# A change to a kernel

A Trainium2 kernel in Tile. Each change is traced through the code before it is run; then its result is given, and at the end why.

## The inputs

From the reference program:

~~~python
D_MODEL = 1024
BATCH = 1
SEQ = 2048
DEPTH = 1
D_INNER = D_MODEL
HEAD_DIM = 64
N_HEADS = D_INNER // HEAD_DIM
N_MIXERS = 2
GRID_W = 64
NA_ROWS = 8
NA_COLS = 16
NA_QBLOCK = 16
NA_KBLOCK = NA_QBLOCK + NA_COLS
DIL_PAIRS = ((128, 1), (512, 4), (2048, 16))
N_DIL_GROUPS = len(DIL_PAIRS)
RMS_EPS = 1e-6
NEG_INF = -1e30
kernel_name = "hybrid_natten_dilated_encoder"
_drawn_inputs = setup_inputs
def setup_inputs(seed: int = 0) -> dict:
    key = jax.random.key(seed)
    ks = jax.random.split(key, 10)
    f32 = jnp.float32
    n_in_a = 4 * D_INNER
    n_in_b = (3 * N_DIL_GROUPS + 1) * D_INNER
    return {
        "x": jax.random.normal(ks[0], (BATCH, SEQ, D_MODEL), f32),
        "norm_0": 1.0 + 0.02 * jax.random.normal(ks[1], (D_MODEL,), f32),
        "w_in_0": jax.random.normal(ks[2], (D_MODEL, n_in_a), f32) * D_MODEL ** -0.5,
        "rpb_0": 0.02 * jax.random.normal(ks[3], (N_HEADS, 2 * NA_ROWS - 1, 2 * NA_COLS - 1), f32),
        "w_out_0": jax.random.normal(ks[4], (D_INNER, D_MODEL), f32) * D_INNER ** -0.5,
        "norm_1": 1.0 + 0.02 * jax.random.normal(ks[5], (D_MODEL,), f32),
        "w_in_1": jax.random.normal(ks[6], (D_MODEL, n_in_b), f32) * D_MODEL ** -0.5,
        "w_out_1": jax.random.normal(ks[7], (D_INNER, D_MODEL), f32) * D_INNER ** -0.5,
        "norm_f": 1.0 + 0.02 * jax.random.normal(ks[8], (D_MODEL,), f32),
    }
def setup_inputs(seed=0):
    import zlib
    import numpy as np
    out = dict(_drawn_inputs(seed))
    spreads = {}
    factors = {'norm_0': 8.0, 'rpb_0': 24.106, 'norm_f': 8.985}
    for name, (base, spread) in spreads.items():
        noise = np.random.default_rng([zlib.crc32(name.encode()), seed]).standard_normal(out[name].shape)
        drawn = base * np.exp(spread * noise) if base else spread * noise
        out[name] = __import__('jax').numpy.asarray(drawn.astype(out[name].dtype))
    for name, factor in factors.items():
        out[name] = (out[name] * factor).astype(out[name].dtype)
    return out
~~~

## The kernel

This version passes the check below. Parts that the changes do not touch are left out, as marked.

~~~python
from contextlib import ExitStack
import numpy as np
import concourse.bass as bass
import concourse.tile as tile
from concourse import mybir
from concourse._compat import with_exitstack
from concourse.masks import make_identity
F32 = mybir.dt.float32
F32R = mybir.dt.float32r
BF16 = mybir.dt.bfloat16
I32 = mybir.dt.int32
AF = mybir.ActivationFunctionType
OP = mybir.AluOpType
PSUM = bass.MemoryType.PSUM
DRAM = bass.MemoryType.DRAM
S, D, H, HD = 2048, 1024, 16, 64
ROWS, GW, KH, KW = 32, 64, 8, 16
NK = D // 128
NU = 4 * D // 256
NP = H // 2
# ... lines 21 to 26 left out
KEY_ROWS = [(0, 11), (4, 19), (12, 27), (20, 32)]
KEY_COLS = [(0, 24), (8, 40), (24, 56), (40, 64)]
ROW_TYPE = [0, 1, 1, 2]
# ... lines 30 to 33 left out
MASK_ALL = sum(sum(n) for n in MASK_N[:2])
LAST_ALL = sum(MASK_N[2])
KINDS = {"q": 0, "k": 4, "v": 8, "g": 12}
def mask_table():
    out = []
    for t, (u0, u1) in enumerate(TYPE_ROWS):
        T = (0, 1, 3)[t]
        for c, (v0, v1) in enumerate(TYPE_COLS):
            C = (0, 1, 3)[c]
            half, qr, col, strip, kr, kc = np.ogrid[:2, T * 8:T * 8 + 8, :8, :(v1 - v0) // 8, T * 8 + u0:T * 8 + u1, :8]
            qc = C * 16 + half * 8 + col
            kc = C * 16 + v0 + strip * 8 + kc
            rs = np.clip(qr - KH // 2, 0, ROWS - KH)
            cs = np.clip(qc - KW // 2, 0, GW - KW)
            ok = (kr >= rs) & (kr < rs + KH) & (kc >= cs) & (kc < cs + KW)
            out.append(np.where(ok, 0.0, NEG).astype(np.float32).reshape(128, -1))
    return np.concatenate(out, axis=1)
def strips(C):
    out = []
    for s in range(KEY_COLS[C][0] // 8, KEY_COLS[C][1] // 8):
        halves = [h for h in range(2) if abs(2 * C + h - s) <= 1]
        out.append((s, s - KEY_COLS[C][0] // 8, halves[0] * 64, len(halves) * 64))
    return out
@with_exitstack
def build(ctx, tc, x, xr, xt, wg, rpb, last, w_out, n0, nf, masks, out):
# ... lines 59 to 63 left out
    k_lo = [dram.tile([128, S], F32, name=f"k_lo{p}") for p in range(NP)]
    sgd = [dram.tile([128, S], F32, name=f"sgd{p}") for p in range(NP)]
    vd = [dram.tile([4, S, 128], F32, name=f"vd{u}") for u in range(2)]
    ogd = [dram.tile([128, 4, NP, 128], F32, name=f"ogd{T}") for T in range(4)]
    def pool(name, bufs):
        p = ctx.enter_context(tc.tile_pool(name=name, bufs=bufs))
        return lambda shape, dt, nm: p.tile(shape, dt, name=nm, tag=name)
    one = ctx.enter_context(tc.tile_pool(name="one", bufs=1))
    xs = pool("xs", 32)
# ... lines 73 to 79 stand in the diff
        if not vhalf:
            t = vp([128, 1024], dt, nm)
            vhalf.extend((t[:, :512], t[:, 512:]))
        return vhalf.pop(0)
# ... lines 84 to 92 stand in the diff
    tiny = ctx.enter_context(tc.tile_pool(name="tiny", bufs=6))
    banks = ctx.enter_context(tc.tile_pool(name="banks", bufs=8, space=PSUM))
    def bank(n, name):
        return banks.tile([128, n], F32, name=name, tag="bank")
    ident = one.tile([128, 128], F32, name="ident")
    make_identity(nc, ident)
    ones = one.tile([128, 128], F32, name="ones")
    nc.vector.memset(ones, 1.0)
    onesr = one.tile([128, 128], F32R, name="onesr")
# ... lines 102 to 104 left out
    accs = [one.tile([128, 512], F32, name=f"acc{i}") for i in range(2)]
    nc.sync.dma_start(g0, n0)
    def rsqrt(y, m, n):
        h = tiny.tile([128, 8], I32, name="h")[:, :n]
        a = tiny.tile([128, 8], F32, name="a")[:, :n]
        nc.vector.tensor_scalar(h, m.bitcast(I32), 1, None, op0=OP.arith_shift_right)
        nc.vector.tensor_scalar(y.bitcast(I32), h, -1, 0x5F3759DF, op0=OP.mult, op1=OP.add)
        for _ in range(3):
            nc.vector.tensor_tensor(a, y, y, OP.mult)
            nc.vector.scalar_tensor_tensor(a, a, -0.5, m, op0=OP.mult, op1=OP.mult)
            nc.vector.scalar_tensor_tensor(y, a, 1.5, y, op0=OP.add, op1=OP.mult)
    MK = []
    def load_masks():
        MK.append(mkp([128, MASK_ALL], BF16, "mk"))
# ... lines 119 to 123 left out
    def load_item(it):
# ... lines 125 to 129 left out
        elif kind == "w":
# ... lines 131 to 133 left out
    def use_item(it):
        kind, a, b = it
        state["event"] = clock[0]
        t = raws.pop(it)
# ... lines 138 to 140 left out
        elif kind == "w":
            u, ph = a
            if KINDS["v"] <= u < KINDS["g"]:
                t = t.rearrange("p (k c) -> p k c", c=256)
                a = u // 2 * 2, ph
# ... lines 146 to 148 left out
                s = slice(u % 2 * 256, u % 2 * 256 + 256)
# ... lines 150 to 153 left out
            nc.scalar.activation(h, t, AF.Copy)
            nc.vector.tensor_tensor(l, t, h.bitcast(F32), OP.subtract)
        else:
            h, l = xs([128, 512], F32R, "woh"), xs([128, 512], F32R, "wol")
            woh[a, b], wol[a, b] = h, l
            nc.scalar.activation(h, t, AF.Copy)
            nc.vector.tensor_tensor(l, t, h.bitcast(F32), OP.subtract)
    rows = {}
    def square(t, half, tile_):
        c = t // 4
        if c not in rows:
            rows[c] = tiny.tile([128, 8], F32, name="ss")
        i = 2 * (t % 4) + half
        nc.scalar.activation(tile_, tile_, AF.Square, accum_out=rows[c][:, i:i + 1])
    def stats(c):
        ss = rows.pop(c)
        m = tiny.tile([128, 8], F32, name="m")[:, :4]
        nc.vector.tensor_tensor(m, ss[:, 0:8:2], ss[:, 1:8:2], OP.add)
        nc.vector.tensor_scalar(m, m, 1.0 / D, EPS, op0=OP.mult, op1=OP.add)
        rsqrt(rt[:, 4 * c:4 * c + 4], m, 4)
    dgs = {}
    def diagonal(c):
        dg = ev([128, 512], F32, "dg")
        for i in range(4):
            nc.vector.tensor_scalar(dg[:, i * 128:(i + 1) * 128], ident, rt[:, 4 * c + i:4 * c + i + 1], None,
# ... lines 179 to 199 left out
    units_two = [(k, j) for j in range(2) for k in "kqg"]
# ... lines 201 to 203 left out
    for n, (k, j, ph, c) in enumerate(halves):
# ... lines 205 to 209 left out
    for n, (k, j, ph, c) in enumerate(halves):
# ... lines 211 to 237 left out
    quiet = [False]
    def consume(n, asked=False):
        for _ in range(n):
# ... lines 241 to 281 left out
    def give(kind, hp, c, t, bank_=False):
        while sum(e[1][0] in "kqg" for e in later) > 1:
# ... lines 284 to 286 left out
        to, at = (lambda o: lay(kind, o), of(kind, t)) if bank_ else (lambda o: o, t)
# ... lines 288 to 325 left out
        nc.scalar.activation(v, p, AF.Copy, scale=rt[:, t:t + 1] if t < 8 else 1.0)
# ... lines 327 to 333 left out
    def seven_products(us, c0, X1, also):
        seq = [(n, P) for n in range(len(us)) for P in order7]
        last = len(us) - 1
# ... lines 337 to 353 left out
        def product(n, P):
            if P in (1, 6, 5):
                B[n, P] = bank(512, "pp")
                for Q in {1: (2,), 6: (7, 4), 5: (3,)}[P]:
                    B[n, Q] = B[n, P]
            x, t = X1[uses[P][1]], F.pop((n, P))
            for k in range(4):
                c = slice(k * 128, k * 128 + 128)
                for m in range(3):
                    nc.tensor.matmul(B[n, P], t[:, int(m == 2), c], x[k][int(m == 1)],
                                     start=P in (1, 6, 5) and k == 0 and m == 0, stop=k == 3 and m == 2,
                                     skip_group_check=True)
                    due(1)
# ... lines 367 to 370 left out
        def add(n, i, P):
# ... lines 372 to 381 left out
        def ahead(i, lead=6):
            n, j = divmod(i, 7)
            if j == 5 and n + 2 <= last:
                for f in ("A21", "A22", "A11"):
                    load_w(n + 2, f)
            if j == 0 and n + 1 <= last:
# ... lines 388 to 392 left out
            if f and n + 1 <= last:
                sum_(n + 1, f)
        def run():
            then = []
            for i, (n, P) in enumerate(seq):
                product(n, P)
# ... lines 399 to 402 left out
                elif P == 6:
                    add(n, "2", 6)
                elif P == 2:
                    if c0 == 0:
                        evac(kind, 2 * j, c0, B[n, 2], then)
                    else:
                        then.append(lambda kind=kind, j=j, p=B[n, 2]: give(kind, 2 * j, c0, p, True))
                elif P == 7:
                    add(n, "3", 7)
                elif P == 5:
                    out_(n, 1, c0 + 1, 5, U[n, "3"], then)
                elif P == 4:
                    out_(n, 1, c0, 4, U[n, 1], then)
                elif P == 3:
# ... lines 417 to 420 left out
                also(n - last, i - 7 * n)
# ... lines 422 to 427 left out
    def load_x(c0, f, k, to):
        r, c = int(f[1]) - 1, int(f[2]) - 1 + c0
        nc.sync.dma_start(to, xt[(4 * r + k) * 128:(4 * r + k + 1) * 128, c * 512:(c + 1) * 512])
    def normed(f, c, k, t):
        nc.vector.scalar_tensor_tensor(t, t, gain(f, k), rb[c], op0=OP.mult, op1=OP.mult)
    def split_to(h, l, t, scale):
        if scale is None:
            nc.scalar.activation(h, t, AF.Copy)
            nc.vector.tensor_tensor(l, t, h.bitcast(F32), OP.subtract)
        else:
            nc.scalar.activation(h, t, AF.Copy, scale=scale)
            nc.vector.scalar_tensor_tensor(l, t, scale, h.bitcast(F32), op0=OP.mult, op1=OP.subtract)
    VR, W = {}, {}
    def load_v0(u, a, b, t=None, cols=slice(0, 512)):
        key = u, a, b
        if key not in VR:
            VR[key] = t or raw([128, 512], F32, "raw")
        o = 512 * b
        nc.sync.dma_start(VR[key][:, cols], wg[KINDS["v"] + 2 * u + a, :, o + cols.start:o + cols.stop])
    def split_v(u, a, b, ks=(0, 1)):
# ... lines 448 to 450 left out
        s, k = slice(a * 256, a * 256 + 256), slice(ks[0], ks[-1] + 1)
        h, l = W[u, b][0][:, k, s], W[u, b][1][:, k, s]
        nc.scalar.activation(h, t[:, k], AF.Copy)
        nc.vector.tensor_tensor(l, t[:, k], h.bitcast(F32), OP.subtract)
        if (a, ks[-1]) == (1, 1):
            for a in range(2):
                del VR[u, a, b]
    ps = {}
    def values_of(X1, u, ts, ks):
        for t in ts:
            if ks[0] == 0:
                ps[t] = bank(512, "pv")
        for k in ks:
            x = X1["B%d%d" % (k // 4 + 1, ts[0] // 4 % 2 + 1)][k % 4]
            h, l = W[u, k // 2][0][:, k % 2], W[u, k // 2][1][:, k % 2]
            for m, (a, b) in enumerate(((x[0], h), (x[0], l), (x[1], h))):
                for t in ts:
# ... lines 468 to 473 stand in the diff
    def stage_one():
        us = [("k", j) for j in range(4)] + [(k, j) for j in range(4) for k in "qg"]
        X1 = {f: [(xs([128, 512], F32R, "h"), xs([128, 512], F32R, "l")) for _ in range(4)]
# ... lines 477 to 493 stand in the diff
            for t, j in hs:
                rows_in[t, j] = mp([128, 512], F32, "row")
                nc.sync.dma_start(rows_in[t, j], xr[t * 128:t * 128 + 128, 512 * j:512 * j + 512])
        def square_rows(*hs):
            for t, j in hs:
                square(t, j, rows_in.pop((t, j)))
        def also(n, i):
            m = n + len(us) - 1
            if (m, i) == (4, 0):
                reorder_rstd(0)
                reorder_rstd(1)
            if m < 8 and i == 2:
                more_rows[m] = xp([128, 512], F32, "row"), xp([128, 512], F32, "row")
                for j in range(2):
                    nc.sync.dma_start(more_rows[m][j], xr[(8 + m) * 128:(9 + m) * 128, 512 * j:512 * j + 512])
            if m < 8 and i == 6:
                for j, t in enumerate(more_rows.pop(m)):
# ... lines 511 to 517 left out
            if (n, i) == (-3, 5):
                spot2 = mkp([128, 3, 512], F32, "spot")
                L2["x11"] = [spot2[:, k] for k in range(3)] + [lp([128, 512], F32, "land")]
                for k in range(4):
                    load_x(2, "x11", k, L2["x11"][k])
            if (n, i) == (-2, 2):
                L2["x21"] = [xp([128, 512], F32, "land") for _ in range(4)]
# ... lines 525 to 531 left out
            if n == 0:
                if i == 0:
                    for a, b in ((0, 0), (1, 0), (0, 1)):
                        load_v0(0, a, b)
                    X2["B11"] = [(xs([128, 512], F32R, "h"), xs([128, 512], F32R, "l")) for _ in range(4)]
                    for k in (0, 1):
                        split_to(*X2["B11"][k], L2["x11"][k], None)
                elif i == 1:
                    for a, b in ((1, 1), (0, 2), (1, 2)):
                        load_v0(0, a, b)
                    for k in (2, 3):
                        split_to(*X2["B11"][k], L2["x11"][k], None)
                    split_v(0, 0, 0)
                    split_v(0, 1, 0)
                elif i == 2:
                    X2["B21"] = [(xs([128, 512], F32R, "h"), xs([128, 512], F32R, "l")) for _ in range(4)]
                    split_v(0, 0, 1)
                elif i == 3:
                    split_v(0, 1, 1)
                    L2["x12"] = [vh([128, 512], F32, "land") for _ in range(4)]
                    for k in range(4):
                        load_x(2, "x12", k, L2["x12"][k])
                    for a in range(2):
                        load_v0(0, a, 3)
                elif i in (4, 5):
# ... lines 557 to 561 left out
        norms = {(-2, 3): ("x11", 0), (-2, 5): ("x11", 1), (-1, 0): ("x11", 2), (-1, 1): ("x11", 3),
                 (-1, 3): ("x21", 0), (-1, 4): ("x21", 1), (-1, 5): ("x21", 2), (-1, 6): ("x21", 3)}
        ahead, run = seven_products(us, 0, X1, also)
        load_v0(0, 0, 0, cols=slice(0, 256))
        load_v0(0, 1, 0, cols=slice(0, 256))
        load("x11", 0)
        load_v0(0, 0, 0, cols=slice(256, 512))
        load_v0(0, 1, 0, cols=slice(256, 512))
        load("x11", 1)
# ... lines 571 to 575 left out
        for k in range(4):
            load("x12", k)
# ... lines 578 to 581 left out
        for k in range(NK):
# ... lines 583 to 585 left out
            elif k == 1:
                split_v(0, 0, 0, (1,))
                split_v(0, 1, 0, (1,))
            elif k % 2 == 0:
# ... lines 590 to 592 left out
            split("B" + f[1:], land[f][k % 4], k % 4, f)
            values_of(X1, 0, (0, 1, 2, 3), (k,))
        for k in range(4):
            split("B12", land["x12"][k], k, "x12")
# ... lines 597 to 600 left out
        values_of(X1, 0, (4, 5), range(4))
        for k in range(4):
            split("B22", land["x22"][k], k, "x22")
        square_rows(*halves_of(0)[6:])
        load_rows(*halves_of(1)[:4])
        values_of(X1, 0, (4, 5), range(4, 8))
# ... lines 607 to 613 left out
        for b in range(4):
            values_of(X1, 0, (6, 7), (2 * b, 2 * b + 1))
# ... lines 616 to 625 left out
        for k in range(4):
            y = ev([128, 512], F32, "y")
            a, b, c = land["x11"][k], land["x12"][k], land["x22"][k]
            nc.scalar.activation(y, b, AF.Copy, scale=gain("x12", k))
            nc.vector.tensor_tensor(b, b, a, OP.subtract)
            nc.vector.scalar_tensor_tensor(c, c, gain("x22", k), y, op0=OP.mult, op1=OP.subtract)
            nc.vector.scalar_tensor_tensor(a, a, gain("x11", k), c, op0=OP.mult, op1=OP.add)
        for t in (6, 7):
            evac_v(0, t, ps[t])
        def tile_v(t, *do):
            values_of(X1, 1, (t,), range(NK))
            for f in do:
                f()
        def t4():
            for k in range(4):
                d = land["x21"][k]
                nc.vector.scalar_tensor_tensor(d, d, gain("x21", k), land["x11"][k], op0=OP.mult, op1=OP.subtract)
        def some(f, x, *ks):
            return lambda: [split(f, land[x][k], k) for k in ks]
        def slot(*is_):
            return lambda: [ahead(i, -1) for i in is_]
        def t1(*ks):
            return lambda: [split("T1", land["x12"][k], k, "x11") for k in ks]
        v = lambda t: lambda: evac_v(1, t, ps[t])
        tile_v(4, some("T2", "x11", 0, 1, 2, 3))
        tile_v(5, v(4), t4, slot(-9), some("T3", "x22", 0, 1))
        tile_v(6, v(5), some("T3", "x22", 2, 3), slot(-8, -7))
        tile_v(7, v(6), lambda: diagonal(0), some("T4", "x21", 0), slot(-6))
        tile_v(0, v(7), lambda: spread_rstd(0), some("T4", "x21", 1), lambda: diagonal(1))
        tile_v(1, v(0), lambda: spread_rstd(1), t1(0, 1, 2))
        tile_v(2, v(1), t1(3), some("T4", "x21", 2, 3))
        values_of(X1, 1, (3,), (0, 1))
        v(2)()
        ahead(-5)
        values_of(X1, 1, (3,), (2, 3))
        ahead(-4)
        ahead(-3)
        values_of(X1, 1, (3,), (4, 5))
        ahead(-2)
        values_of(X1, 1, (3,), (6, 7))
        ahead(-1)
        v(3)()
# ... lines 668 to 679 stand in the diff
                    load_ahead()
                    load_e(0, xp)[0]()
                elif i == 1:
                    load_e(0, xp)[1]()
                    load_masks()
                if i in (1, 2, 3, 4):
                    consume(1)
                if i == 5:
                    consume(2)
                if i in (4, 5):
                    bias(0, 0, i - 4)
                if i == 3:
                    for f in load_k(0, 0) + [load_q(0, 0)]:
                        f()
                if i == 5:
                    split_q(0, 0)
        ahead, run = seven_products(units_two, 2, X2, also)
        def pair(u, ts, *do):
            for b in range(4):
                values_of(X2, u, ts, (2 * b, 2 * b + 1))
# ... lines 700 to 703 left out
        def block(f, x, *ks):
            def g():
                if f not in X2:
                    X2[f] = [(xs([128, 512], F32R, "h"), xs([128, 512], F32R, "l")) for _ in range(4)]
# ... lines 708 to 715 left out
        def v(u, *ts):
            return lambda: [evac_v(u, t, ps[t]) for t in ts]
        def t123(*ks):
            def g():
                for k in ks:
                    a, b, c = x11[k], x12[k], x22[k]
                    nc.vector.tensor_tensor(c, c, b, OP.subtract)
                    nc.vector.tensor_tensor(b, b, a, OP.subtract)
                    nc.vector.tensor_tensor(a, a, c, OP.add)
            return g
        def t4(*ks):
            def g():
                for k in ks:
                    nc.vector.tensor_tensor(x21[k], x21[k], x11[k], OP.subtract)
            return g
# ... lines 731 to 737 stand in the diff
        def t1(*ks):
            def g():
                for k in ks:
                    split_to(*X2["B12"][k], x12[k], None)
                X2["T1"] = X2["B12"]
            return g
        pair(0, (8, 9), both(w(0, 3), lambda: spread_rstd(3)), both(lw(1, 0), block("B12", x12, 0, 1)), block("B12", x12, 2, 3),
             block("B22", x22, 0, 1))
        pair(0, (10, 11), both(v(0, 8, 9), block("B22", x22, 2, 3)), t123(0), t123(1), lw(1, 1))
        pair(0, (12, 13), v(0, 10, 11), t123(2), t123(3), both(t4(0, 1, 2, 3), lw(1, 2)))
        pair(0, (14, 15), both(v(0, 12, 13), w(1, 0)), both(w(1, 1), lw(1, 3)), w(1, 2), w(1, 3))
        pair(1, (12,), v(0, 14, 15), form("T2", x11, 0), form("T2", x11, 1))
        pair(1, (13,), both(v(1, 12), form("T2", x11, 2)), form("T2", x11, 3))
        pair(1, (14,), both(v(1, 13), form("T3", x22, 0)), form("T3", x22, 1))
        pair(1, (15,), both(v(1, 14), lambda: ahead(-9, -1)), form("T3", x22, 2), form("T3", x22, 3))
        pair(1, (8,), both(v(1, 15), lambda: ahead(-8, -1)), t1(0), t1(1), lambda: ahead(-7, -1))
        pair(1, (9,), both(v(1, 8), t1(2)), t1(3), lambda: ahead(-6, -1), form("T4", x21, 0))
        pair(1, (10,), both(v(1, 9), form("T4", x21, 1)), form("T4", x21, 2), form("T4", x21, 3))
# ... lines 756 to 763 left out
    def projections():
        for n, (kind, j, ph, c) in enumerate(halves):
            state["half"] = n
            w = (KINDS[kind] + j, ph)
# ... lines 768 to 783 left out
    KT, VT, QT, EM, SG, E = {}, {}, {}, {}, {}, {}
    LAST, stored_at = {}, {}
    order = [(p, 0) for p in range(NP)] + [(p, T) for p in range(NP) for T in (1, 2)] + [(p, 3) for p in range(NP)]
    pairs = [(p, T, (h, h + 1)) for p, T in order for h in (0, 2)]
    N = len(pairs)
    lastp = {T: p for p, T in order}
    def slot(T, p):
        return 7 if p == lastp[T] else p - (p > lastp[T])
    def width(C):
        return KEY_COLS[C][1] - KEY_COLS[C][0]
    def load_k(p, T):
        r0, r1 = KEY_ROWS[T]
        n = (r1 - r0) * GW
        must(*[("k", p, c) for c in range(r0 // 8, (r1 + 7) // 8)])
        KT[p, T] = []
        def keys(src):
            t = kp([128, 960], F32R, "kt")
            KT[p, T].append(t.rearrange("p (r c) -> p r c", c=GW))
            nc.sync.dma_start(t[:, :n].bitcast(F32), src[p][:, r0 * GW:r1 * GW])
        return [lambda: keys(k_hi), lambda: keys(k_lo)]
    def load_q(p, T):
        must(("q", p, T))
        def queries():
            QT[p, T] = t = lp([128, 512], F32, "qr")
            nc.sync.dma_start(t, qd[p][:, T * 512:T * 512 + 512])
        return queries
    def split_q(p, T):
        t = QT[p, T]
        QT[p, T] = h, l = qp([128, 512], F32R, "qh"), qp([128, 512], F32R, "ql")
        split_to(h, l, t, HD ** -0.5)
    def load_v(p, T):
        r0, r1 = KEY_ROWS[T]
        must(*[("v", p // 4, t) for t in range(r0 // 2, (r1 + 1) // 2)])
        rows = vd[p // 4][p % 4].rearrange("(k s) d -> k s d", s=8)[8 * r0:8 * r1]
        VT[p, T] = t = vp([128, 1024], F32, "vt").rearrange("p (s d) -> p s d", s=8)
        nc.sync.dma_start(t[:8 * (r1 - r0)], rows)
    def load_sg(p, T):
        must(("g", p, T))
        SG[p, T] = sp([128, 512], F32, "sgt")
        nc.sync.dma_start(SG[p, T], sgd[p][:, T * 512:T * 512 + 512])
    def load_e(p, pool_=None):
        def rows(s):
            t = (pool_ or ep)([128, 512], F32, "e")[:, :480]
            E[p, s] = t.rearrange("p (u v) -> p u v", v=32)
            nc.sync.dma_start(t, rpb[2 * p + s])
        return [lambda: rows(0), lambda: rows(1)]
    def bias(p, ty, cty):
        m0 = sum(sum(n) for n in MASK_N[:ty]) + sum(MASK_N[ty][:cty])
        (u0, u1), (v0, v1) = TYPE_ROWS[ty], TYPE_COLS[cty]
        n = MASK_N[ty][cty]
        sh = lambda a: a.rearrange("p (s u v) -> p s u v", u=u1 - u0, v=8)
        for s in range(2):
            t = mp([128, 512], F32, "em")[:, :n]
            EM[p, ty, cty, s] = t
            (nc.gpsimd if attending[0] or not s else nc.vector).tensor_tensor(
                sh(t), E[p, s][:, u0 + 4:u1 + 4, v0 + 8:v1 + 8].rearrange("p u (s v) -> p s u v", v=8), sh(MK[0][:, m0:m0 + n]), OP.add)
    def load_last(p):
# ... lines 841 to 848 stand in the diff
            for s in range(2):
                EM[p, 2, cty, s] = t = ts.pop(0)[:, :n]
                fs.append(lambda t=t, a=at, n=n, s=s: nc.sync.dma_start(t, last[2 * p + s, :, a:a + n]))
# ... lines 852 to 858 stand in the diff
        r0, r1 = KEY_ROWS[T]
        got = []
        for C in cs:
            c0, c1 = KEY_COLS[C]
            qs = slice(C * 128, C * 128 + 128)
            pst = [bank((r1 - r0) * (c1 - c0), f"s{s}") for s in range(2)]
            for m, (qq, kk) in enumerate(((qh, kh), (qh, kl), (ql, kh))):
                for s in range(2):
# ... lines 867 to 932 stand in the diff
            nc.vector.tensor_tensor(og, o, SG.pop((p, T)), OP.mult)
            def keep():
                nc.sync.dma_start(ogd[T][:, :, slot(T, p)], og.rearrange("p (i q) -> p i q", i=4))
                written.add(("og", p, T))
                stored_at[p, T] = clock[0]
            def direct():
                t = lp([128, 512], F32R, "last")
                LAST[T] = h, l = t[:, :256], t[:, 256:]
                nc.scalar.activation(h, og[:, :256], AF.Copy)
                nc.vector.tensor_tensor(l, og[:, :256], h.bitcast(F32), OP.subtract)
            if T == 3 and p == lastp[T]:
                store(("last", T), 2, direct)
            store(("og", p, T), 4, keep)
    late = {}
    def late_loads():
        for j in range(2):
            nc.sync.dma_start(accs[j], bass.AP(tensor=nf.tensor, offset=nf.offset + 512 * j,
                                               ap=[[0, 128], [1, 512]]))
            store(("nf", j), 40, lambda j=j: nc.scalar.activation(accs[j], accs[j], AF.Copy, scale=-float(D) ** 0.5 * 2 * ROOT[0] * 0.375 * ROOT_K ** 2))
        late["nf"] = accs
    RES, G, Y = {}, {}, {}
    tiles = S // 128
    def parts(n):
        T, i = divmod(n, 4)
        return NK - 1 if T == 3 and i < 2 else NK
    def og_ready(n):
        T = n // 4
# ... lines 960 to 964 left out
        T, i = divmod(n, 4)
# ... lines 966 to 971 left out
    def split_og(n):
# ... lines 973 to 975 left out
        for j in range(2):
            s = slice(4 * j, min(4 * j + 4, parts(n)))
            nc.scalar.activation(h[:, s], t[:, s], AF.Copy)
            nc.vector.tensor_tensor(l[:, s], t[:, s], h[:, s].bitcast(F32), OP.subtract)
        G[n] = [(h[:, i], l[:, i]) for i in range(parts(n))]
        if parts(n) < NK:
            q = slice(n % 4 * 128, n % 4 * 128 + 128)
            G[n].append((LAST[n // 4][0][:, q], LAST[n // 4][1][:, q]))
    squared = [0]
    def add_rows(n, j, ps):
        xr = RES.pop((n, j))
        state["event"] = clock[0]
        if j == 0:
            Y[n] = [], tiny.tile([128, 8], F32, name="st3")
        y, st = (raw if j else ev)([128, 512], F32, "y"), Y[n][1]
        Y[n][0].append(y)
        if n == tiles - 1:
            cut = [slice(0, 256), slice(256, 512)] if j else [slice(0, 512)]
            for s in cut:
                nc.vector.tensor_tensor(y[:, s], ps[:, s], xr[:, s], OP.add)
            for k, s in enumerate(cut):
                to = st[:, (j if k == 0 else 5):(j if k == 0 else 5) + 1]
                nc.scalar.activation(xr[:, s], y[:, s], AF.Square, scale=0.5 ** 0.5, accum_out=to)
            w = (raw if j else ev)([128, 512], F32, "yw")
            nc.vector.tensor_tensor(w, y, late["nf"][j], OP.mult)
            Y[n][0][j] = w
            if j == 0:
                nc.vector.tensor_scalar(st[:, 6:7], st[:, 0:1], 0.5 * D * EPS, None, op0=OP.add)
            else:
                nc.vector.tensor_scalar(st[:, 7:8], st[:, 1:2], st[:, 6:7], None, op0=OP.add)
            squared[0] += 1
            return
        nc.vector.tensor_tensor(y, ps, xr, OP.add)
        def square():
            nc.scalar.activation(xr, y, AF.Square, scale=0.5 ** 0.5, accum_out=st[:, j:j + 1])
            squared[0] += 1
        store(("y", n, j), 5, square)
    def finish(n):
        y, st = Y[n]
        h, r, a = st[:, 2:3], st[:, 3:4], st[:, 4:5]
        def root():
            if n == tiles - 1:
                nc.vector.tensor_scalar(h, st[:, 5:6], st[:, 7:8], None, op0=OP.add)
# ... lines 1019 to 1023 left out
            nc.vector.scalar_tensor_tensor(r, a, 0.5 * ROOT[1], r, op0=OP.subtract, op1=OP.mult)
            nc.vector.scalar_tensor_tensor(a, r, h, r, op0=OP.mult, op1=OP.mult)
            nc.vector.scalar_tensor_tensor(a, a, 10 / (3 * ROOT_K), a, op0=OP.subtract, op1=OP.mult)
            nc.vector.scalar_tensor_tensor(r, a, 5 / ROOT_K ** 2, r, op0=OP.add, op1=OP.mult)
        def scale():
            if n == tiles - 1:
                nc.scalar.activation(y[0], y[0], AF.Copy, scale=r)
                nc.vector.tensor_scalar(y[1], y[1], r, None, op0=OP.mult)
            else:
                for j in range(2):
                    nc.vector.scalar_tensor_tensor(y[j], y[j], r, late["nf"][j], op0=OP.mult, op1=OP.mult)
# ... lines 1035 to 1038 left out
        if ended[0]:
            store(("y", n), 12, root)
            store(("y", n), 24, scale)
            store(("y", n), 44, send)
        else:
            roots.append((clock[0] + 8, n, root, scale, send))
    roots = []
    ended = [False]
    def run_roots():
        while roots and (roots[0][0] <= clock[0] or ended[0]):
            _, n, root, scale, send = roots.pop(0)
            root()
            store(("y", n), 9, scale)
            store(("y", n), 27, send)
    turns_ = [(0, 0), (1, 0), (2, 0), (0, 1), (1, 1), (2, 1)] + [(n, j) for n in range(3, tiles) for j in range(2)]
    place = {}
    for k, (n, j) in enumerate(turns_):
        place.setdefault(n, k)
    ready = dict(loaded=2, split=1, res=RES_EARLY)
    def outputs():
# ... lines 1059 to 1062 left out
        def ahead(k, i=0):
# ... lines 1064 to 1070 left out
            n = ready["split"]
            near = 2 if quiet[0] else -1
            if n < ready["loaded"] and place[n] <= k + near and clock[0] - loaded_at[n] >= 28 and whole(n):
                split_og(n)
                ready["split"] += 1
        for k, (n, j) in enumerate(turns_):
# ... lines 1077 to 1080 left out
            while n >= ready["split"]:
                while not whole(ready["split"]):
                    yield None
                split_og(ready["split"])
                ready["split"] += 1
            p = bank(512, "po")
# ... lines 1087 to 1100 left out
                ahead(k, i)
            while k >= ready["res"]:
                more_rows()
            add_rows(n, j, p)
            if j == 1:
                del G[n]
                finish(n)
    z = ev([128, 512], BF16, "z")
    nc.gpsimd.memset(z, 0.0)
# ... lines 1110 to 1122 stand in the diff
    alive = [True]
    def feed(n, calm=0):
        credit[0] += n
        while credit[0] > 0 or credit[0] > -calm_debt and clock[0] - state["event"] < calm:
            if alive[0]:
                got = next(fill, None)
                if got is None:
                    alive[0] = False
                    continue
            else:
                got = next(outs, None)
                if got is None:
                    due(max(credit[0], 0.0))
                    credit[0] = min(credit[0], 0.0)
                    return
            credit[0] -= got
            due(got)
    def later_loads(fs, lag, step):
        for k, f in enumerate(fs):
            store(("load",), lag + k * step, f)
# ... lines 1143 to 1200 stand in the diff
        due(1)
    due(1e9)
def kernel(**inputs):
    import concourse.bacc as _bacc
    import ml_dtypes
    from concourse.bass_utils import run_bass_kernel_spmd as _run
    x = np.asarray(inputs["x"]).reshape(S, D)
    xp = x.reshape(4, 8, 8, 8, D).transpose(0, 2, 1, 3, 4).reshape(S, D)
    xc = x.reshape(ROWS, 8, 8, D).transpose(0, 2, 1, 3).reshape(S, D)
# ... lines 1210 to 1216 left out
    last, at = [], MASK_ALL
    for (v0, v1), n in zip(TYPE_COLS, MASK_N[2]):
        t = spread.reshape(H, 128, 15, 32)[:, :, u0 + 4:u1 + 4, v0 + 8:v1 + 8]
        t = t.reshape(H, 128, u1 - u0, (v1 - v0) // 8, 8).transpose(0, 1, 3, 2, 4).reshape(H, 128, n)
        last.append(np.where(masks[:, at:at + n] == 0, t, np.float32(NEG)))
        at += n
# ... lines 1223 to 1225 left out
    arrays = {
        "x": np.ascontiguousarray(xp),
# ... lines 1228 to 1231 left out
        "last": np.ascontiguousarray(np.concatenate(last, axis=2)),
# ... lines 1233 to 1238 left out
    args = [nc.dram_tensor(f"in_{n}_dram", a.shape, mybir.dt.from_np(a.dtype), kind="ExternalInput").ap()
            for n, a in arrays.items()]
    args.append(nc.dram_tensor("out_0_dram", (S, D), F32, kind="ExternalOutput").ap())
# ... lines 1242 to 1246 left out
~~~

## The check

Each version is built for the chip and then run in the instruction-level simulator with its race detector on. The run must end, and the outputs must be finite and agree with the reference within bounds. A version can fail by a data race, a semaphore race, a deadlock, NaN or inf, wrong values, a read of memory that it has not written, or a refusal by the build. The simulator fills memory that was never written with NaN and refuses most reads of bytes that still belong to an earlier tile. Tile gives a tile its slot at its first write; tiles of one tag take their slots in the order in which the code first writes them, while other ready work may be reordered; a deadlock over slots is found when the kernel is built.

## Change 1, to the kernel above

~~~diff
--- before.py
+++ after.py
@@ -73,7 +73,7 @@
     wp = pool("wp", 8)
     raw = pool("raw", 6)
     kp = pool("kp", 4)
-    qp = pool("qp", 4)
+    qp = pool("qp", 2)
     vp = pool("vp", 2)
     vhalf = []
     def vh(shape, dt, nm):
@@ -84,9 +84,12 @@
     sp = pool("sp", 2)
     xp = pool("xp", 8)
     mkp = pool("mkp", 1)
-    pa = pool("pa", 2)
+    pt = pool("pt", 2)
     mp = pool("mp", 6)
-    ep = pool("ep", 4)
+    ep = pool("ep", 2)
+    def thirds(dt):
+        t = pt([128, 1536], dt, "third")
+        return [t[:, i * 512:i * 512 + 512] for i in range(3)]
     lp = pool("lp", 1)
     ev = pool("ev", 8)
     rbp = pool("rbp", 3)
@@ -468,6 +471,13 @@
                     o = slice(t % 4 * 128, t % 4 * 128 + 128)
                     nc.tensor.matmul(ps[t], a[:, o], b, start=k == 0 and m == 0, stop=k == NK - 1 and m == 2)
                     due(1)
+    spare = []
+    def place_of(slot_):
+        if slot_ is None:
+            if not spare:
+                spare.extend(thirds(F32R))
+            return spare.pop()
+        return slot_[0]([128, slot_[1]], F32R, "t")[:, :512] if isinstance(slot_, tuple) else slot_
     X2 = {}
     L2 = {}
     more_rows = {}
@@ -477,17 +487,19 @@
               for f in ("B12", "B11", "B21", "B22")}
         spot = mkp([128, 3, 512], F32, "spot")
         land = {f: [p([128, n], F32, "land")[:, :512] for _ in range(4)]
-                for f, p, n in (("x12", kp, 960), ("x22", qp, 512), ("x11", vh, 512))}
+                for f, p, n in (("x12", kp, 960), ("x11", vh, 512))}
+        land["x22"] = thirds(F32) + [accs[0]]
+        third = thirds(F32R)
         land["x21"] = [spot[:, k] for k in range(3)] + [lp([128, 512], F32, "land")]
-        slots = [(mp, 512)] * 6 + [(ep, 512)] * 2 + [(sp, 512)] * 2 + [(pa, 768)] * 2 + [(vh, 512)] * 4
-        slots += [(qp, 512)] * 4 + [(kp, 960)] * 4
+        slots = [(mp, 512)] * 6 + [(qp, 512)] * 2 + [(sp, 512)] * 2 + third[:2] + [(vh, 512)] * 4
+        slots += third[2:] + [None] * 3 + [(kp, 960)] * 4
         def load(f, k):
             load_x(0, f, k, land[f][k])
         def split(f, t, k, scale=None):
             if f == "T1":
                 X1.setdefault(f, []).append((xs([128, 512], F32R, "h"), xs([128, 512], F32R, "l")))
             elif f[0] == "T":
-                X1.setdefault(f, []).append(tuple(p([128, n], F32R, "t")[:, :512] for p, n in (slots.pop(0), slots.pop(0))))
+                X1.setdefault(f, []).append((place_of(slots.pop(0)), place_of(slots.pop(0))))
             split_to(*X1[f][k], t, scale and gain(scale, k))
         rows_in = {}
         def load_rows(*hs):
@@ -668,12 +680,14 @@
         run()
     def stage_two():
         x12, x11, x21 = L2["x12"], L2["x11"], L2["x21"]
-        x22 = [qp([128, 512], F32, "land") for _ in range(4)]
+        x22 = thirds(F32) + [accs[0]]
+        third = thirds(F32R)
+        spare.clear()
         for k in range(4):
             load_x(2, "x22", k, x22[k])
         slots = {"T2": [(mp, 512)] * 4 + [(kp, 960)] * 4,
-                 "T3": [(sp, 512)] * 2 + [(pa, 768)] * 2 + [(qp, 512)] * 3 + [(lp, 512)],
-                 "T4": [(vh, 512)] * 4 + [(mp, 512)] * 2 + [(ep, 512)] * 2}
+                 "T3": [(sp, 512)] * 2 + third + [(lp, 512), None, None],
+                 "T4": [(vh, 512)] * 4 + [(mp, 512)] * 2 + [(qp, 512)] * 2}
         def also(n, i):
             if n == 0:
                 if i == 0:
@@ -731,7 +745,7 @@
         def form(f, x, *ks):
             def g():
                 for k in ks:
-                    h, l = (p([128, n], F32R, "t")[:, :512] for p, n in slots[f][2 * k:2 * k + 2])
+                    h, l = (place_of(a) for a in slots[f][2 * k:2 * k + 2])
                     X2.setdefault(f, []).append((h, l))
                     split_to(h, l, x[k], None)
             return g
@@ -841,8 +855,9 @@
         if p % 2:
             ts = [mp([128, 512], F32, "em") for _ in range(6)]
         else:
-            m = mkp([128, 3, 512], F32, "em")
-            ts = [ep([128, 512], F32, "em") for _ in range(4)] + [m[:, 0], m[:, 1]]
+            m = mkp([128, 1536], F32, "em")
+            e = [ep([128, 512], F32, "em") for _ in range(2)]
+            ts = [m[:, :288], m[:, 288:576], m[:, 576:960], m[:, 960:1344], e[0], e[1]]
         fs = []
         at = 0
         for cty, n in enumerate(MASK_N[2]):
@@ -852,7 +867,7 @@
             at += n
         return fs
     X, PT, O, ST = {}, {}, {}, {}
-    def scores(i):
+    def scores(i, between=None):
         p, T, cs = pairs[i]
         kh, kl = KT[p, T]
         qh, ql = QT[p, T]
@@ -867,66 +882,92 @@
                     a = slice(s * 64, s * 64 + 64)
                     nc.tensor.matmul(pst[s], qq[a, qs], kk[a, :r1 - r0, c0:c1].rearrange("p r (s c) -> p s r c", c=8), start=(m == 0), stop=(m == 2))
             got.append((C, pst))
-        for C, pst in got:
+        ST[i] = st = tiny.tile([128, 12], F32, name="st")
+        for j, (C, pst) in enumerate(got):
             n = (r1 - r0) * width(C)
-            ST[i, C] = st = tiny.tile([128, 6], F32, name="st")
             X[i, C] = [xp([128, 512], F32, f"x{s}")[:, :n] for s in range(2)]
             for s in range(2):
+                o = 2 * j + s
                 nc.vector.tensor_tensor_reduce(X[i, C][s], pst[s], EM[p, ROW_TYPE[T], COL_TYPE[C], s], -1.0, 1e38,
-                                               OP.add, OP.min, st[:, s:s + 1])
+                                               OP.add, OP.min, st[:, o:o + 1])
+            if between and j == 0:
+                between()
             for s in range(2):
-                nc.scalar.activation(X[i, C][s], X[i, C][s], AF.Exp, bias=st[:, s:s + 1], scale=-1.0,
-                                     accum_out=st[:, 2 + s:3 + s])
+                o = 2 * j + s
+                nc.scalar.activation(X[i, C][s], X[i, C][s], AF.Exp, bias=st[:, o:o + 1], scale=-1.0,
+                                     accum_out=st[:, 4 + o:5 + o])
     def normalise(i):
-        for C in pairs[i][2]:
-            st = ST.pop((i, C))
-            nc.vector.reciprocal(st[:, 4:6], st[:, 2:4])
+        st = ST.pop(i)
+        nc.vector.reciprocal(st[:, 8:12], st[:, 4:8])
+        for j, C in enumerate(pairs[i][2]):
             for s in range(2):
-                nc.gpsimd.tensor_scalar(X[i, C][s], X[i, C][s], st[:, 4 + s:5 + s], 0.5, op0=OP.mult, op1=OP.mult)
+                o = 8 + 2 * j + s
+                nc.gpsimd.tensor_scalar(X[i, C][s], X[i, C][s], st[:, o:o + 1], 0.5, op0=OP.mult, op1=OP.mult)
     def split(C):
         return [b for b in strips(C) if b[3] == 128], [b for b in strips(C) if b[3] == 64]
-    def turns(i):
+    def places(i):
+        cs = pairs[i][2]
+        put = {}
+        at = 1024
+        for j, C in enumerate(cs):
+            full, part = split(C)
+            for b, blk in enumerate(full):
+                for s in range(2):
+                    put[C, blk[0], s] = j * 512 + b * 256 + s * 128
+            for blk in part:
+                for s in range(2):
+                    put[C, blk[0], s] = at
+                    at += 64
+        return put, at
+    def turns(i, odd):
         p, T, cs = pairs[i]
         k = 8 * (KEY_ROWS[T][1] - KEY_ROWS[T][0])
+        put, end_ = places(i)
+        PT[i] = t = pt([128, 1536], F32, "pta")
+        ph = [bank(512, f"ph{h}") for h in range(3)]
+        todo = [[], []]
         for C in cs:
             full, part = split(C)
-            halves_ = [full + [b for b in part if b[2] == 64 * h] for h in range(2)]
-            t = PT[i, C] = pa([128, 768], F32, "pta")
-            slots = t.rearrange("p (n h q) -> p h n q", h=2, q=64)
-            ph = [bank(384, f"ph{h}") for h in range(2)]
-            for j in range(3):
-                for s in range(2):
+            for s in range(2):
+                for blk in full:
                     for h in range(2):
-                        if j < len(halves_[h]):
-                            o, at, q = j * 128 + s * 64, halves_[h][j][1] * k, slice(64 * h, 64 * h + 64)
-                            nc.tensor.transpose(ph[h][:k, o:o + 64], X[i, C][s][q, at:at + k], ident[q, q])
+                        todo[h].append((put[C, blk[0], s] + 64 * h, C, s, blk[1] * k))
+                for blk in part:
+                    todo[blk[2] // 64].append((put[C, blk[0], s], C, s, blk[1] * k))
+        long_ = int(len(todo[1]) > len(todo[0]))
+        for h in range(2):
+            todo[h].sort(key=lambda e: (e[0] // 512 - (h == long_)) % 3)
+        for n in range(len(todo[long_])):
             for h in range(2):
-                n = len(halves_[h])
-                put = (lambda o, i_: nc.scalar.activation(o, i_, AF.Copy)) if h else nc.vector.tensor_copy
-                put(slots[:k, h, :2 * n], ph[h][:k, :128 * n].rearrange("p (n q) -> p n q", q=64))
+                if n < len(todo[h]):
+                    o, C, s, at = todo[h][n]
+                    q = slice(64 * h, 64 * h + 64)
+                    nc.tensor.transpose(ph[o // 512][:k, o % 512:o % 512 + 64], X[i, C][s][q, at:at + k], ident[q, q])
+        for n, b in enumerate((1, 2, 0)):
+            w = min(512, end_ - b * 512)
+            o, i_ = t[:k, b * 512:b * 512 + w], ph[b][:k, :w]
+            if n % 2 == odd:
+                nc.scalar.activation(o, i_, AF.Copy)
+            else:
+                nc.vector.tensor_copy(o, i_)
     def values(i):
         p, T, cs = pairs[i]
         k = 8 * (KEY_ROWS[T][1] - KEY_ROWS[T][0])
+        put, _ = places(i)
         if cs[0] == 0:
             O[p, T] = bank(512, "o")
         o = O[p, T]
         vt = VT[p, T]
+        t = PT.pop(i)
         for C in cs:
             X.pop((i, C))
-        def product(C, s, blk, t, at, first, last):
-            strip, _, q0, nq = blk
-            nc.tensor.matmul(o[s * 64:s * 64 + 64, C * 128 + q0:C * 128 + q0 + nq],
-                             vt[:k, strip, s * 64:s * 64 + 64], t[:k, at:at + nq],
-                             start=first, stop=last, skip_group_check=True)
-        for C in cs:
             full, part = split(C)
-            for b, blk in enumerate(full):
+            for b, (strip, _, q0, nq) in enumerate(full + part):
                 for s in range(2):
-                    product(C, s, blk, PT[i, C], b * 256 + s * 128, b == 0, False)
-            for h, blk in enumerate(part):
-                for s in range(2):
-                    product(C, s, blk, PT[i, C], 512 + s * 128 + blk[2], False, h == len(part) - 1)
-            del PT[i, C]
+                    at = put[C, strip, s]
+                    nc.tensor.matmul(o[s * 64:s * 64 + 64, C * 128 + q0:C * 128 + q0 + nq],
+                                     vt[:k, strip, s * 64:s * 64 + 64], t[:k, at:at + nq],
+                                     start=b == 0, stop=b == len(full + part) - 1, skip_group_check=True)
         if cs[1] == 3:
             del VT[p, T]
             og = ev([128, 512], F32, "og")
@@ -1110,13 +1151,13 @@
     zp = bank(512, "zp")
     for _ in range(21):
         nc.tensor.matmul(zp, z[:, :128], z, start=True, stop=True)
-    early = 96 * (12 - len(units_two)) + 192
-    first = 8
-    kept = 60
-    amount = [(early - kept - 3 * first) / 48] * 48 + [(384 + kept - 30) / 18] * 18
-    calm_debt = amount[0] / 2
-    for i in range(3):
-        amount[i] += first
+    cycles = len(order)
+    dense, end_of_it = 28.0, 24
+    amount = [dense] * 25
+    amount[0] += 8
+    amount[1] += 16
+    calm_debt = dense / 4
+    amount += [(96 * (12 - len(units_two)) + 546 - sum(amount) - end_of_it) / (cycles - 25)] * (cycles - 25) + [end_of_it]
     fill = projections()
     outs = outputs()
     credit = [0.0]
@@ -1143,58 +1184,68 @@
     def all_loads():
         while any(e[1][0] == "load" for e in later):
             later.pop(0)[2]()
-    def begin(i):
+    def next_sums(m):
+        return next((n for n in range(m + 1, cycles) if order[n][1] < 2), None)
+    def begin(m):
         all_loads()
-        m = i // 2
         quiet[0] = True
-        if i % 2 == 0 and i < N:
-            p, T = order[m]
-            load_v(p, T)
-            ty = ROW_TYPE[T]
+        if m >= 1:
+            later_loads([lambda: load_sg(*order[m - 1])], 1, 0)
+        if m < cycles:
+            later_loads([lambda: load_v(*order[m])], 4, 0)
+        if m + 1 < cycles:
+            nx = order[m + 1]
+            if nx[1] == 3:
+                later_loads(load_last(nx[0]), 12, 1.5)
+            later_loads(load_k(*nx), 14 if nx[1] < 3 else 22, 5)
+        if m == 0:
+            bias(0, 0, 2)
+            later_loads(load_e(order[1][0]), 5, 3)
+    def middle(m):
+        if 1 <= m < cycles:
+            split_q(*order[m])
+        if m + 1 < cycles:
+            later_loads([load_q(*order[m + 1])], 1, 0)
+    def tables(m):
+        p, T = order[m]
+        ty = ROW_TYPE[T]
+        if (p, ty, 0, 0) not in EM:
             for cty in range(3):
-                if (p, ty, cty, 0) not in EM:
-                    bias(p, ty, cty)
-                    quiet[0] = i == 0
-            if m + 1 < len(order):
-                nx = order[m + 1]
-                kh, kl = load_k(*nx)
-                if nx[1] == 3:
-                    later_loads(load_last(nx[0]), 1, 1.5)
-                elif nx[0] != p:
-                    later_loads(load_e(nx[0]), 5, 3)
-                later_loads([kh, kl], 9, 4)
-        if i % 2 == 0 and 2 <= i <= N:
-            p, T = order[m - 1]
-            later_loads([lambda: load_sg(p, T)], 15, 0)
-    def middle(i):
-        m = i // 2
-        if i % 2 and m + 1 < len(order):
-            split_q(*order[m + 1])
-        if i == 0 or i % 2 and m + 2 < len(order):
-            later_loads([load_q(*order[m + (2 if i else 1)])], 1, 0)
+                bias(p, ty, cty)
+            quiet[0] = False
     stage_one()
     stage_two()
     attending[0] = True
-    for i in range(N + 2):
-        a = amount[i]
-        begin(i)
-        feed(a * 0.25)
-        if quiet[0]:
-            run_roots()
+    for m in range(cycles + 1):
+        a = amount[m]
+        begin(m)
+        feed(a * 0.15)
+        run_roots()
+        feed(a * 0.15)
+        middle(m)
+        feed(a * 0.15)
+        if m:
+            normalise(2 * m - 1)
         feed(a * 0.2)
-        middle(i)
-        feed(a * 0.55, 8)
-        if 0 < i <= N:
-            normalise(i - 1)
-        if i > 1:
-            turns(i - 2)
-        if i == N + 1:
+        if m < cycles:
+            tables(m)
+        feed(a * 0.35, 8)
+        if m:
+            turns(2 * m - 2, 0)
+            turns(2 * m - 1, 1)
+        if m == cycles:
             all_loads()
             feed(6)
-        if i < N:
-            scores(i)
-        if i > 1:
-            values(i - 2)
+        else:
+            scores(2 * m)
+            scores(2 * m + 1, lambda: normalise(2 * m))
+        if m:
+            values(2 * m - 2)
+            values(2 * m - 1)
+        n = next_sums(m)
+        if 0 < m and n and order[m][1] < 2:
+            for f in load_e(order[n][0]):
+                f()
     ended[0] = True
     store(("roots",), 8, run_roots)
     while next(outs, 0) != 0:
~~~

### Trace

1. Hunks in order.
- `qp` goes from 4 slots to 2. `pa` (2×768) is replaced by `pt` (2×1536), `ep` goes from 4 to 2, and `thirds` cuts a `pt` tile in three.
- `place_of` and `spare` are added.
- stage_one: `x22` lands in a `pt` tile plus `accs[0]`; the T slots move to `qp` and `pt`.
- stage_two: the same for `x22`, T3 and T4; `form` uses `place_of`.
- `load_last`: new slices of one `mkp` tile plus two `ep` tiles.
- `scores` and `normalise`: one `st` [128,12] per pair, and a `between` hook.
- `turns`: one `pt` tile and three PSUM banks per pair, with transposes placed by `places`.
- `values`: the matmuls read the pair's one `pt` tile at the offsets of `places`.
- `amount` is recomputed; `begin`, `middle`, `tables` and the main loop now run per cycle of two pairs.

2. SBUF per partition. `qp` −4096 B, `pa` −6144 B, `pt` +12288 B, `ep` −4096 B, `st` +32 B per slot. The net change is a decrease of about 2 KiB, so space closes.

3. `pt` slots in stage_one.
- The slots list has 6+2+2+2+4+1+3+4 = 24 entries: T2 takes 0–7, T3 takes 8–15, T4 takes 16–23.
- Tile A (x22 k0–2) is first written by the x22 loads.
- Tile B (`third`) is first written at T3 k=1 (entries 10, 11).
- Tile C (`spare`) is first written at T4 k=0 (entry 17), in `tile_v(7, ...)`.
- C needs A released. A's last readers are the T3 splits for k=0–2, in `tile_v(5)` and `tile_v(6)`, which come earlier and do not need C. No cycle forms.
- `spare.clear()` in stage_two follows three pops, so the list is already empty.

4. stage_two. The new `x22` tile waits for B or C to be released by stage one's products, all issued before `run()` ends. T3's list has 2+3+3 = 8 entries; the two `None` entries fall at k=3, by which time x22 k0–2 have been split. `x22[3]` is `accs[0]`, written by its DMA first. Other uses of `accs` in the projections are left out, so the verdict does not rest on them.

5. `qp` with 2 slots. `split_q(0,0)` stands in stage_two's `also` at n==0, i==5 and needs both slots, which T4 k=3 now holds. The old code had three T3 tiles in four `qp` slots. `order7` is left out, so the position of T4's product cannot be shown. `split_q` only waits on matmuls of the last unit, and `scores(0)` comes after them. In the loop, `middle(m)` follows `scores` of m−1, so the old pair is free.

6. `load_last` slice widths. Row type 2 has 12 key rows and column widths 24, 32, 24, giving n = 288, 288, 384, 384, 288, 288. The slices are 288, 288, 384, 384, then two `ep` tiles, and they end at 1344 ≤ 1536. The `mkp` tile needs `MK[0]` released. The last `bias` is `tables(22)`, since order[22] = (7,1) and order[23] = (7,2) reuses it. `load_last(0)` comes in `begin(23)`, after that.

7. `ep` with 2 slots.
- `load_e(1)` at m=0 is read by `tables(1)`.
- At m=1, `load_e(2)` is issued after `tables(1)`.
- At m=7, `next_sums` gives 8 → (0,1), so E[0] is loaded.
- At m=8, n is 9, and 9 is (0,2), whose T=2 fails `< 2`; the generator goes on to 10 → (1,1).
- At m=9, T=2 skips the load. At m=22, n is None.
Every load follows the previous table's readers in program order.

8. `st` indices. o = 2j+s runs 0–3, the sums sit at 4–7 and the reciprocals at 8–11. `between` normalises pair 2m, all four of whose sums were written in `scores(2m)`. Pair 2m+1 is normalised in the next cycle, before `turns`. No column is read unwritten.

9. `strips`.
- C=0: s=0 and 1 are full; s=2 is part with q0=64.
- C=1: s=1 is part with q0=0; s=2 and 3 are full; s=4 is part with q0=64.
- For cs=(0,1), `put` holds the full blocks of C0 at 0–511 and of C1 at 512–1023. Parts sit at 1024 and 1088 (C0 s2, half 1), 1152 and 1216 (C1 s1, half 0), 1280 and 1344 (C1 s4, half 1). `end_` is 1408.
- All 512, 512 and 384 copied columns are written on partitions :k.

10. PSUM banks against row tiles. The old code had `ph[h]`, one bank per half, so the transposes reading partitions 0–63 (`ident[q, q]`, q=0:64) and those reading 64–127 never shared a bank. The new code writes `ph[o // 512]`, and `put + 64 * h` places both halves in the same bank on the same partitions :k.
- `todo[0]` has 4 entries in bank 0, 4 in bank 1 and 2 in bank 2. `todo[1]` has 4, 4 and 4, so `long_` = 1.
- h=0 sorts to banks 0,0,0,0,1,1,1,1,2,2. h=1 has key (b−1)%3 and sorts to 1,1,1,1,2,2,2,2,0,0,0,0.
- The issue sequence is (h0 b0, h1 b1)×4, (h0 b1, h1 b2)×4, (h0 b2, h1 b0)×2, then h1 b0 ×2.

11. Does the rotation keep the row tiles apart? Within one n it does. At the boundaries it does not. n=3 ends with h1 writing bank 1, and the very next TensorE instruction is n=4 h0 writing bank 1. Likewise n=7 h1 writes bank 2 and n=8 h0 writes bank 2 next.

12. Is anything ordering those neighbours? Both are TensorE instructions on disjoint columns, so they have queue order only and no semaphore wait stands between them. The Trainium skill, "TensorE: Matmul & The Clock Gate", states that matmuls start and end in order, but that those on different row groups run concurrently, a few ns apart. The Trainium skill, "PSUM — Partial Sum Buffer", states that different row tiles may not access one bank at once, that software must synchronise them, and that such writes raise a collision. With k=88, both writes cover quadrants 0–2 of bank 1. The suspicion stands.

13. Pair (2,3). C2's parts are s=3 (half 0) and s=6 (half 1); C3's part is s=5 (half 0). `todo[0]` has 12 entries and `long_` = 0. h0 runs banks 1,2,0 and h1 runs 0,1,2. n=3 issues h0 b1 then h1 b0; n=4 issues h0 b2 then h1 b1. One instruction separates h0's last bank-1 write from h1's first, again with no wait.

14. `values`. Each C starts with `start=b == 0` per quadrant pair s, and finishes all its blocks before the next C clears the bits. The first full block covers all 128 columns, so the parts accumulate correctly. Both input operands start at partition 0, a single row tile.

15. Banks in a cycle, beside those that `feed` claims: 3+3 for `turns`, 4+4 for `scores`, and one `o`. Each of these is released by copies, reduces or, for `o`, the gate multiply, issued earlier than the next claim, so no cycle shows among them. `xp` holds 8 tiles, which `turns` frees before `scores`.

16. Weighing. The slot handovers close on program order, with unseen parts around `accs` and `order7`. The standing fault is step 11. In `turns(0, 0)` at m=1, consecutive transposes from row tiles 64 and 0 write bank `ph1` with no wait, and this recurs every cycle. The forecast is a PSUM bank conflict, first at n=3→4. The rotation lowers the certainty, in case only boundary neighbours collide.

Verdict before the run: it fails with a data race (chance of passing: 42 in 100).

### Result

The version failed with a data race.

~~~text
PsumBankConflict: PSUM bank conflict (core 0): PE WRITE(ph1_4869) and the earlier PE WRITE(ph1_4869) both use PSUM bank 2, partitions 0-31, and nothing orders them: the earlier instruction is PE instruction #2442 and engine PE is only synchronized with PE instructions through #2384. PSUM collision: two Tensor Engine matmuls from different row tiles (stationary operands at SBUF partitions 64 and 0, tiling mode 64x128) write the same PSUM bank quadrant (partitions 0-87 and 0-87) without ordering. The PE array runs different row tiles of one tiling mode concurrently; on trn2 this is NRT error 1004 (PSUM_COLLISION) at 4 or more fp32 columns per matmul and silently wrong sums at 1-2 columns.
Prior Instruction I-4878 :  PE Matmult out=[dt.float32@ph1_4869_set+448:[[512, 88], [1, 64]]] in=[dt.float32@ident_151_set+8256:[[128, 64], [1, 64]], dt.float32@x1_4734_set+32944:[[512, 64], [1, 88]]] start_tensor_calc=True stop_tensor_calc=True is_transpose=True tile_size=(64, 128) tile_position=(64, 0) 
Current Instruction I-4879 :  PE Matmult out=[dt.float32@ph1_4869_set:[[512, 88], [1, 64]]] in=[dt.float32@ident_151_set:[[128, 64], [1, 64]], dt.float32@x0_4733_set+88:[[512, 64], [1, 88]]] start_tensor_calc=True stop_tensor_calc=True is_transpose=True tile_size=(64, 128) tile_position=(0, 0) 
~~~

## Trying a fix

Step 11 already found this: at n=3 to n=4, h1 ends in `ph1` columns 448-511 from row tile 64 (I-4878), and h0 starts `ph1` at column 0 from row tile 0 (I-4879), unordered. A repair must keep both halves of a bank on one row tile.

~~~diff
--- before.py
+++ after.py
@@ -926,22 +926,18 @@
         PT[i] = t = pt([128, 1536], F32, "pta")
         ph = [bank(512, f"ph{h}") for h in range(3)]
-        todo = [[], []]
+        todo = []
         for C in cs:
             full, part = split(C)
             for s in range(2):
-                for blk in full:
-                    for h in range(2):
-                        todo[h].append((put[C, blk[0], s] + 64 * h, C, s, blk[1] * k))
-                for blk in part:
-                    todo[blk[2] // 64].append((put[C, blk[0], s], C, s, blk[1] * k))
-        long_ = int(len(todo[1]) > len(todo[0]))
-        for h in range(2):
-            todo[h].sort(key=lambda e: (e[0] // 512 - (h == long_)) % 3)
-        for n in range(len(todo[long_])):
-            for h in range(2):
-                if n < len(todo[h]):
-                    o, C, s, at = todo[h][n]
-                    q = slice(64 * h, 64 * h + 64)
-                    nc.tensor.transpose(ph[o // 512][:k, o % 512:o % 512 + 64], X[i, C][s][q, at:at + k], ident[q, q])
+                for blk in full + part:
+                    todo.append((put[C, blk[0], s], C, s, blk))
+        todo.sort(key=lambda e: (e[0] // 512 - 1) % 3)
+        for o, C, s, (_, strip, q0, nq) in todo:
+            to = ph[o // 512][:k, o % 512:o % 512 + nq]
+            from_ = X[i, C][s][:, strip * k:strip * k + k]
+            if nq == 128:
+                nc.tensor.transpose(to, from_, ident[:, q0:q0 + nq])
+            else:
+                nc.tensor.matmul(to, from_, ident[:, q0:q0 + nq], start=True, stop=True)
         for n, b in enumerate((1, 2, 0)):
             w = min(512, end_ - b * 512)
~~~

Every write into a `ph` bank now reads all 128 partitions, so one row tile serves all three banks and queue order suffices. Full blocks land as the same 128 columns; a part is picked by 64 identity columns, the other half adding zeros because `X` is finite. Layout, slots, banks and copies stay. Risks are rounding in the fp32 selector matmul and a later fault hidden in the reworked loop, which the first run never reached. Chance of passing: 73 in 100.

The patched version passed the check.

The run confirms that transposes over all 128 partitions, with identity-column matmuls for the parts, cure the fault and give right values; the patched version was not run on a chip. It gives up the two halves' overlap on separate row tiles. "A repair must keep both halves of a bank on one row tile" is too strong: separate banks or a wait would do. The first run had entered the reworked loop, since `turns` is first called at m=1; what it had not reached is the rest of the loop.

## Why change 1 failed

The rule, from the Trainium skill, "PSUM — Partial Sum Buffer", is that different row tiles may not access one bank at once, and that software must synchronise them. The kernel before the change was protected by `ph[h]`, one bank per half.

With 64 fp32 columns per write, skill and message both give error 1004, so a run on a chip would be expected to end with that error too (not run).

The trace in hindsight. Step 13 miscounts: by the sequence it lists itself, two instructions (h1 b0 at n=3 and h0 b2 at n=4) separate h0's last bank-1 write from h1's first, not one. Its point that no wait stands between them is unaffected. Steps 10 to 12 decided it and hold. The result settles the doubt of step 16: the rotation does not protect, and one boundary pair suffices. It does not settle "only boundary neighbours collide", nor the pair of step 13, since the run stopped at the first conflict and the patched version has no half-row transposes in `turns`. Steps 4 and 5 rested on left-out lines (`accs`, `order7`); step 6 inferred `MASK_N[2]` from key rows and column widths. The build found no deadlock over slots, which supports steps 3 to 7 and 15.

To carry over. When a change moves TensorE outputs to other PSUM tiles, list for each bank the start partitions of the operands that write it. Two row tiles of one tiling mode in one bank and quadrant need a wait or an explicit drain, separate banks, or a rewrite as one row tile; staggering the issue order is not synchronisation.
